# A change to a kernel

A Trainium2 kernel in raw Bass. Each change is traced through the code before it is run; then its result is given, and at the end why.

## The inputs

From the reference program:

~~~python
D_MODEL = 1024
BATCH = 1
SEQ = 256
DEPTH = 2
GRID_W = 64
CTX_LEN = 256
CHUNK = 64
GLA_HEADS = 4
GLA_DK = 64
GLA_DV = 128
GLA_GATE_RANK = 16
GLA_GATE_TAU = 16.0
ATT_Q_HEADS = 8
ATT_KV_HEADS = 2
ATT_HEAD_DIM = 64
ATT_GROUP = ATT_Q_HEADS // ATT_KV_HEADS
ROPE_AXIS_DIM = ATT_HEAD_DIM // 2
ROPE_THETA = 10000.0
Q_BLOCK = 128
HGRN_HEADS = 8
HGRN_DF = 128
HGRN_DV = D_MODEL // HGRN_HEADS
D_FF = ((8 * D_MODEL + 3 * 256 - 1) // (3 * 256)) * 256
EVEN_SIZES = (GLA_HEADS * GLA_DK, GLA_HEADS * GLA_DK, GLA_HEADS * GLA_DV, GLA_HEADS * GLA_DV, 2 * GLA_GATE_RANK,
              ATT_Q_HEADS * ATT_HEAD_DIM, ATT_KV_HEADS * ATT_HEAD_DIM, ATT_KV_HEADS * ATT_HEAD_DIM)
ODD_SIZES = (HGRN_HEADS * HGRN_DF,) * 3 + (HGRN_HEADS * HGRN_DV,) * 2
EVEN_MIX = GLA_HEADS * GLA_DV + ATT_Q_HEADS * ATT_HEAD_DIM
ODD_MIX = HGRN_HEADS * HGRN_DV
N_EVEN = (DEPTH + 1) // 2
N_ODD = DEPTH // 2
EPS = 1e-6
ADA_CHUNKS = 6
H_A = 8
Q_LORA = 256
KV_LORA = 128
NOPE_DIM = 64
def setup_inputs(seed=0):
    out = dict(first_inputs(seed))
    for name, value in second_inputs(seed + 1).items():
        if name != "x":
            out[name + "_2"] = value
    return out
def setup_inputs(seed=0):
    import zlib
    import numpy as np
    out = dict(_drawn_inputs(seed))
    spreads = {}
    factors = {'norm_post_mix': 3.748,
     'norm_pre_ffn': 3.39,
     'norm_post_ffn': 4.23,
     'gla_b_gate': 8.0,
     'gla_out_norm': 5.585,
     'att_q_norm': 8.0,
     'att_k_norm': 8.0,
     'hgrn_lower_bounds': 8.0,
     'hgrn_out_norm': 6.597,
     'norm1_g_2': 8.0,
     'norm2_g_2': 6.705,
     'mla_q_norm_g_2': 8.0,
     'mla_w_uq_2': 4.082,
     'mla_kv_norm_g_2': 8.0,
     'mla_qn_g_2': 8.0,
     'mla_kn_g_2': 8.0,
     's5_a_re_f_2': 64.0,
     's5_a_im_f_2': 59.496,
     's5_b_re_f_2': 64.0,
     's5_b_im_f_2': 64.0,
     's5_c_re_f_2': 64.0,
     's5_c_im_f_2': 64.0,
     's5_log_dt_f_2': 64.0,
     's5_a_re_b_2': 64.0,
     's5_a_im_b_2': 59.832,
     's5_b_re_b_2': 64.0,
     's5_b_im_b_2': 64.0,
     's5_c_re_b_2': 64.0,
     's5_c_im_b_2': 64.0,
     's5_log_dt_b_2': 64.0}
    for name, (base, spread) in spreads.items():
        noise = np.random.default_rng([zlib.crc32(name.encode()), seed]).standard_normal(out[name].shape)
        drawn = base * np.exp(spread * noise) if base else spread * noise
        out[name] = jnp.asarray(drawn.astype(out[name].dtype))
    for name, factor in factors.items():
        out[name] = (out[name] * factor).astype(out[name].dtype)
    return out
~~~

## The kernel

This version passes the check below. Parts that the changes do not touch are left out, as marked.

~~~python
from contextlib import ExitStack
import itertools
import math
import numpy as np
import concourse.bass as bass
from concourse import mybir
F32 = mybir.dt.float32
F32R = mybir.dt.float32r
U8 = mybir.dt.uint8
ALU = mybir.AluOpType
ACT = mybir.ActivationFunctionType
AX = mybir.AxisListType
D = 1024
KT = 8
T = 512
# ... lines 16 to 22 left out
    at = 0
# ... lines 24 to 39 left out
    at = 0
# ... lines 41 to 47 left out
    early, at = at, stay
# ... lines 49 to 53 left out
NSTAY, NEARLY, NLATE = _cst_layout()
# ... lines 55 to 59 left out
    def then_inc(self, sem, step):
        return self
# ... lines 62 to 65 left out
        self.sems, self.n, self.at, self.bank, self.ends = {}, {}, {}, {}, {}
# ... lines 67 to 80 left out
    def __init__(self, p, name, e, core=None, stage="start"):
        self.p, self.E, self.name, self.e, self.stage = p, p.E, name, e, stage
        self.core = {"seen": {}, "table": None, "turn": {}, "free": {}, "frees": {}} if core is None else core
        self.kind = stage.split(".")[-1]
        self.own = None
    def on(self, stage):
        return type(self)(self.p, self.name, self.e, self.core, stage)
# ... lines 88 to 97 left out
        key = (of or self.stage,) + key if key else None
# ... lines 99 to 102 left out
        if key in self.E.at or not self.E.counting:
            self._wait(*self.E.at[key])
        return self.p.ps[self.E.bank[key]] if key in self.E.bank else None
# ... lines 106 to 110 left out
    def fence(self, *stages):
        for (stage, _), (name, n) in list(self.E.ends.items()):
            if stage in stages and not self.E.counting:
                self._wait(name, n)
        self.core["free"], self.core["turn"] = {}, {}
# ... lines 116 to 118 left out
    def mm(self, out, w, x, start, stop):
        if self.e is None:
            return BLANK
        return self.e.matmul(out, w, x, start=start, stop=stop, skip_group_check=True)
    def mm3(self, out, w, x, start, stop):
        for n, (i, j) in enumerate(((0, 1), (0, 0), (1, 0))):
            ins = self.mm(out, w[i], x[j], start and n == 0, stop and n == 2)
        return ins
    def tr(self, out, a):
        if self.e is None:
            return BLANK
        return self.e.transpose(out, a, self.p.c("ident"))
    def take(self, lo=0, hi=8):
        i = lo + self.core["turn"].get((lo, hi), 0) % (hi - lo)
        self.core["turn"][lo, hi] = self.core["turn"].get((lo, hi), 0) + 1
        self.vacant(i)
        return i, self.p.ps[i]
    def vacant(self, i):
        if i in self.core["free"]:
            stage, key = self.core["free"][i]
            self.wait_ge(*key, of=stage)
    def until(self, i, *key):
        self.core["free"][i] = (self.stage, key)
# ... lines 142 to 146 left out
    def add(self, out, a, b):
        return self.tt(out, a, b, ALU.add)
# ... lines 149 to 154 left out
    def stt(self, out, a, s, b, op0, op1):
        return BLANK if self.e is None else self.e.scalar_tensor_tensor(out=out, in0=a, scalar=s, in1=b, op0=op0, op1=op1)
    def copy(self, out, a):
        return BLANK if self.e is None else self.e.tensor_copy(out, a)
    def fill(self, out, value=0.0):
        return BLANK if self.e is None else self.e.memset(out, value)
# ... lines 161 to 169 left out
    def table(self, func):
        t = TABLES.get(func)
        if t and t != self.core["table"]:
            self.core["table"] = t
            if self.e is not None:
                self.e.preload_act_table_set(t)
    def act(self, out, a, func, scale=1.0, bias=0.0, accum=None):
        self.table(func)
        if self.e is None:
            return BLANK
        if accum is None:
            return self.e.activation(out, a, func, bias=bias, scale=scale)
        return self.e.activation(out, a, func, bias=bias, scale=scale, accum_out=accum)
    def copy(self, out, a, scale=None):
        if self.e is None:
            return BLANK
        return self.e.activation(out, a, ACT.Copy) if scale is None else self.e.activation(out, a, ACT.Copy, scale=scale)
class Sp(Engine):
    def dma(self, out, in_):
        return BLANK if self.e is None else self.e.dma_start(out, in_)
    def full(self, name, *key):
        n = self.E.up(name, (self.stage,) + key, 16)
        if self.E.counting:
            self.E.ends[self.stage, name] = (name, n)
        return self.E.sem(name), 16
    def slot_free(self, i):
        for stage, key in self.core["frees"].get(i, ()):
            self.wait_ge(*key, of=stage)
    def slot_until(self, i, *keys):
        self.core["frees"][i] = keys
def together(*gens):
    gens = list(gens)
    while gens:
        for g in list(gens):
            if next(g, "end") == "end":
                gens.remove(g)
def steps(gen, n):
    return itertools.islice(gen, n)
class Program:
    def __init__(self, nc, ctx, io):
        self.nc, self.ctx, self.io = nc, ctx, io
        self.E = Events(nc, ctx)
        sb = lambda n, shape, dt=F32: ctx.enter_context(nc.sbuf_tensor("sb_" + n, shape, dt))
        self.vec = sb("vec", [128, NVEC])
        self.cst = sb("cst", [128, NCST])
# ... lines 215 to 217 left out
        self.SX = sb("SX", [128, 2, KT, 2])
        self.MM = [sb(f"M{i}", [128, 48, 2]) for i in range(2)]
        self.COS = [sb(f"CO{i}", [128, 4, 2, KT]) for i in range(2)]
        self.RW = sb("RW", [128, 512])
        self.RS = sb("RS", [128, T])
        self.RA = sb("RA", [128, 2048])
        self.NW = 22816 - 512 - 160 + 256 + (4228 - NCST)
        self.slots = [sb(f"slot{i}", [128, 4096]) for i in range(2)]
# ... lines 226 to 235 left out
        self.PS = ctx.enter_context(nc.psum_tensor("ps", [128, 8, 512], F32))
        self.ps = [self.PS[:, i, :] for i in range(8)]
    def room(self, at, *shape):
        return shaped(self.R, at, self.NW, shape)
    def room2(self, at, *shape):
        return shaped(self.R2, at, self.NW - 12288, shape)
    def v(self, name, i=0, n=1):
        a, _ = VEC[name]
        return self.vec[:, a + i:a + i + n]
# ... lines 245 to 247 left out
    def eps(self, rows=128):
        return self.v("eps")[0:rows, 0:1]
    def hp(self, k, n):
        return self.HP[:, 0, k, 0:n], self.HP[:, 1, k, 0:n]
    def wp(self, x):
        return self.WP[:, x, 0, :], self.WP[:, x, 1, :]
# ... lines 254 to 267 left out
    def __init__(self, room, at=0, end=None):
        self.room, self.at, self.end = room, at, end
# ... lines 270 to 276 left out
class Start:
# ... lines 278 to 281 left out
        a, _ = VEC["c"]
        self.src = p.vec[:, a:a + 32]
    def sp(self, sp):
        p, io, sp = self.p, self.p.io, sp.on(self.name)
        sp.dma(p.vec[:, :], io["vec"]).then_inc(*sp.full("full_vec", "vec"))
        sp.dma(p.cst[:, 0:256], io["cst"][:, 0:256]).then_inc(*sp.full("full_cst", "cst"))
        sp.dma(p.X[:, :, :], io["xT"]).then_inc(*sp.full("full_x", "x"))
    def act(self, act):
        act = act.on(self.name)
        act.wait_ge("vec")
        act.act(self.e, self.src, ACT.Exp, scale=-1.0).then_inc(*act.sig("exp"))
# ... lines 293 to 299 stand in the diff
        dve.recip(self.r, self.e).then_inc(*dve.sig())
        src4 = self.src.rearrange("p (b w k) -> p b w k", b=2, w=2)
        r4 = self.r.rearrange("p (b w k) -> p b w k", b=2, w=2)
        dve.wait_ge()
        for b, w in itertools.product(range(2), range(2)):
            dve.mul(p.SX[:, b, :, w], src4[:, b, w, :], r4[:, b, w, :]).then_inc(*dve.sig("sx", b, w))
    def pe(self, pe):
        pe.on(self.name).wait_ge("cst")
class Mods:
    def __init__(self, p, n, W, bias, blk, l, pre, post, pre2, post2, pause, bufs, more_bufs=None, kn=2):
        self.p, self.n, self.kn, self.nq = p, n, kn, 8 // kn
        self.W, self.blk, self.l, self.pause = p.io[W][l], blk, l, pause
        self.rows = ((0, 1, pre, 1.0), (1, 2, post, 0.0), (2, 4, pre2, 1.0), (2, 5, post2, 0.0))
        self.bias = VEC[bias][0] + 48 * l
        self.M, self.CO = p.MM[n % 2], p.COS[n % 2]
        self.loads, self.chain = 3 * self.nq, {}
# ... lines 316 to 321 stand in the diff
        s, buf = self.at[g]
        return s, buf.rearrange("p (k n) -> p k n", k=self.kn)
    def load(self, sp, g):
        r, q = divmod(g, self.nq)
        sp = sp.on(self.name(r))
        s, view = self.view(g)
        sp.slot_free(s)
        rows = 128 * self.kn
        src = self.W[rows * q:rows * q + rows, 2048 * r:2048 * r + 2048]
        sp.dma(view, src.rearrange("(k p) n -> p k n", p=128)).then_inc(*sp.full(f"full_slot{s}", "full", q))
        sp.slot_until(s, (self.name(r), ("rows", q)))
    def wait_co(self, e, j):
        e.wait_ge("co", of=self.name(self.rows[j][0]))
# ... lines 335 to 338 left out
    def rows_pe(self, pe, r, q, ks=None):
# ... lines 340 to 344 left out
        view = self.view(self.nq * r + q)[1]
# ... lines 346 to 358 left out
    def pe(self, pe, parts=(0, 1, 2)):
# ... lines 360 to 375 left out
    def act(self, act, parts=(0, 1, 2)):
# ... lines 377 to 385 left out
    def cols_dve(self, dve, r):
        p, M, e = self.p, self.M, dve.on(self.name(r))
        e.wait_ge("turned")
        P = p.ps[7][:, :].rearrange("p (m j x) -> p m j x", m=4, j=4)
        bb = p.vec[:, self.bias + 16 * r:self.bias + 16 * r + 16].rearrange("p (j m) -> p m j", j=4)
# ... lines 391 to 394 left out
        for j, (part, idx, name, one) in enumerate(self.rows):
# ... lines 396 to 404 left out
    def dve(self, dve, parts=(0, 1, 2)):
        for r in parts:
            for _ in range(self.nq * (1 + self.pause) + 2):
                yield
            self.cols_dve(dve, r)
            yield
# ... lines 411 to 413 left out
        self.mods, self.r, self.at = mods, r, 8 * r
# ... lines 415 to 434 left out
class Norm:
    def __init__(self, p, stage, n0, j, shift, mods, x=None, context=None, two=False):
        if context is not None:
            n0 = TC
        self.p, self.stage, self.n0, self.j, self.shift, self.mods = p, stage, n0, j, shift, mods
        self.off = 0 if context is None else TC
        self.x, self.bank = x, 6 if x is None else 0 if x[0] != "odd.res" else 3
# ... lines 442 to 447 stand in the diff
        for _ in self.sums_pe(pe):
            pass
        if self.x is not None and self.x[0] in ("even.res", "ffn0.res", "odd.res", "mla.out", "s5.glu"):
            self.idle_pe(pe)
# ... lines 452 to 454 left out
        for _ in range(7):
# ... lines 456 to 505 left out
    def context_dve(self, dve):
        p, dve = self.p, dve.on(self.stage)
        for _ in range(10):
# ... lines 509 to 511 left out
        for t in range(KT + 1):
# ... lines 513 to 518 left out
            if t:
                hp = p.HP[:, :, t - 1, 0:TC]
# ... lines 521 to 523 left out
    def head_act(self, act, meanwhile=None):
        p, a, rs = self.p, self.s0, self.p.RS[:, self.off:self.off + T - self.n0]
        for t in range(KT):
            if self.x is not None:
                act.wait_ge(*self.x[1:], t, of=self.x[0])
# ... lines 529 to 534 left out
        act.act(rs, rs, ACT.Exp, scale=-0.5).then_inc(*act.sig("rstd"))
    def log_act(self, act, rs, ps):
# ... lines 537 to 542 stand in the diff
            i = act.act(p.H[:, t, a:b], p.H[:, t, a:b], ACT.Identity, scale=sc, bias=sh)
        i.then_inc(*act.sig("h", t))
    def dve(self, dve):
        self.dve_head(dve)
        for t in range(KT):
            self.dve_one(dve, t)
            if t % 2 == 0:
                self.dve_shift(dve, t)
    def dve_head(self, dve):
        dve.wait_ge("sumsq")
        dve.wait_ge("rstd")
    def dve_one(self, dve, t):
        p, n0, o, n = self.p, self.n0, self.off, T - self.n0
# ... lines 556 to 571 stand in the diff
        act.copy(p.HP[:, 0, k, o:o + n], p.H[:, k, n0:T]).then_inc(*act.sig("hi", k))
    def dve_part(self, dve, k):
        p, n0, o, n = self.p, self.n0, self.off, T - self.n0
        dve.wait_ge("h", k)
        dve.wait_ge("hi", k)
        dve.sub(p.HP[:, 1, k, o:o + n], p.H[:, k, n0:T], p.HP[:, 0, k, o:o + n].bitcast(F32)).then_inc(*dve.sig("hp", k))
# ... lines 578 to 620 left out
class ByFour(Norm):
    @staticmethod
    def turned(x):
# ... lines 624 to 626 left out
    def part(self, t, w):
        return self.p.H[:, t, :].rearrange("p (s g n) -> p s g n", s=4, g=2)[:, :, 1 - w]
    def dve_one(self, dve, t):
        p = self.p
        h = p.H[:, t, :].rearrange("p (s n) -> p s n", s=4)
        dve.mul(h, self.turned(p.X[:, t, :]), p.RS[:, :].rearrange("p (s n) -> p s n", s=4)).then_inc(*dve.sig("xn", t))
# ... lines 633 to 647 left out
class Resid:
    def __init__(self, p, name, down, src, n0, j, mods, sq):
        self.p, self.name, self.down, self.src, self.n0, self.j, self.mods, self.sq = p, name, down, src, n0, j, mods, sq
        self.groups = ((0, 1), (2, 3), (4, 5), (6, 7)) if down.add else ((0, 1, 2, 3, 4, 5), (6, 7))
        self.bank = 0 if down.banks is None else 4
        self.late = 6 if n0 == 0 else 8
        self.context = self.ahead = self.proj = self.gap = None
    def amid(self, context, proj):
        self.context, self.proj, self.ahead = context, proj, proj.pieces
# ... lines 657 to 730 left out
    def dve(self, dve):
# ... lines 732 to 745 left out
        for t in range(KT):
            if self.down.add:
                ps = dve.wait_ge("sum", self.down.c, t, of=self.src)[:, 0:n]
# ... lines 749 to 755 left out
        for t in range(KT):
            self.block(dve, t)
# ... lines 758 to 764 stand in the diff
        self.last = [max(x for x, piece in enumerate(self.list) if piece[0] == n) for n in range(len(loads))]
    def sp(self, sp, beside=None, first=0):
        for n in range(first, len(self.loads)):
# ... lines 768 to 770 left out
    def load(self, sp, n):
        s, parts = self.slots[n], self.loads[n][1]
        sp.slot_free(s)
        for m, (view, src) in enumerate(parts):
# ... lines 775 to 784 stand in the diff
                act.wait_ge("used", max(y for y in range(len(self.prior.list)) if y % 4 == x), of=self.prior.name)
            elif self.free is not None:
                self.free(act, x)
            act.copy(self.p.WP[:, x % 4, 0, :], self.p.slots[self.slots[n]][:, c:c + 1024]).then_inc(*act.sig("whi", x))
    def dve_part(self, dve, x):
        if x < len(self.list):
            n, c, _ = self.list[x]
            dve.wait_ge("whi", x)
            dve.sub(self.p.WP[:, x % 4, 1, :], self.p.slots[self.slots[n]][:, c:c + 1024], self.p.WP[:, x % 4, 0, :].bitcast(F32)).then_inc(*dve.sig("w", x))
# ... lines 794 to 805 left out
    def act_ahead(self, act):
        for x in range(len(self.list)):
            if x or not self.four:
                self.act_part(act, x + 3)
            yield x
    def dve_ahead(self, dve, beside=None):
# ... lines 812 to 816 left out
            yield x
# ... lines 818 to 823 stand in the diff
        return kn * D, [(view, W[128 * a:128 * (a + kn), :].rearrange("(k p) n -> p k n", p=128))]
    return [load(a, min(4, k1 - 2 * two - a)) for a in range(k0, k1 - 2 * two, 4)] + [load(a, 2) for a in range(k1 - 2 * two, k1, 2)]
def out_loads(W, order):
    def load(ks):
        part = lambda i: lambda s: s[:, 1024 * i:1024 * i + 1024]
        return 4096, [(part(i), W[128 * k:128 * k + 128, :]) for i, k in enumerate(ks)]
    return [load(order[0:4]), load(order[4:8])]
def four_pe(p, pe, pieces, x, n, u, cols, amid=None):
    bs = []
# ... lines 833 to 854 left out
def tokens4_pe(p, pe, pieces, u, small=None):
    bs = []
# ... lines 857 to 878 left out
def narrow_pe(p, pe, pieces, u, blocks):
    bs = []
# ... lines 881 to 886 left out
        for a, (kind, c0, m, at, _) in enumerate(blocks):
# ... lines 888 to 903 left out
class Small:
    K = 0
    def __init__(self, p, u, load, raw, z, keys, wide, values):
        self.p, self.u, self.load, self.raw, self.z, self.keys, self.wide, self.values = p, u, load, raw, z, keys, wide, values
# ... lines 908 to 936 left out
        b, ps = e.take()
# ... lines 938 to 943 left out
        ps = e.wait_ge("out", u, 0)
# ... lines 945 to 948 left out
        ps = e.wait_ge("out", u, 1)
        e.copy(self.wide, ps[:, :]).then_inc(*e.sig("taken", u, 1))
        ps = e.wait_ge("out", u, 2)
        e.copy(self.z, ps[:, :]).then_inc(*e.sig("taken", u, 2))
    def turned_act(self, e):
        ps = e.wait_ge("turned")
        e.copy(self.values.rearrange("p j x -> p (j x)"), ps[:, :]).then_inc(*e.sig("values"))
class Down:
    def __init__(self, p, c, kt, n, x, bufs, Y, add=False, last=False, resid=None, banks=None):
        self.p, self.c, self.kt, self.n, self.x, self.bufs, self.Y, self.add, self.last, self.resid = p, c, kt, n, x, bufs, Y, add, last, resid
# ... lines 959 to 964 left out
        p, c, last = self.p, self.c, k == self.kt - 1
# ... lines 966 to 989 left out
    def pe(self, pe, pieces, amid=None):
# ... lines 991 to 1008 left out
    def act(self, act, ahead, ready, beside=()):
# ... lines 1010 to 1020 left out
    def dve_part(self, dve, k):
        if k < self.kt:
            hi, lo = self.bufs[k % len(self.bufs)]
            dve.wait_ge("xhi", self.c, k)
            dve.sub(lo, self.x(k), hi.bitcast(F32)).then_inc(*dve.sig("xp", self.c, k))
# ... lines 1026 to 1028 left out
    def dve(self, dve, ahead, beside=()):
# ... lines 1030 to 1050 left out
    def __init__(self, p, n, W, MIX, n0, norm, mods, order, ready, prior=None, free=None, banks=None):
        self.p, self.name, self.n0, self.ready = p, f"{n}.out", n0, ready
        nt = T - n0
        self.pieces = Pieces(p, self.name, out_loads(W, order))
        self.pieces.prior, self.pieces.free = prior, free
# ... lines 1056 to 1075 left out
    def pe(self, pe, k0=0):
        for k in range(k0, KT):
            self.row_pe(pe, k)
        if self.resid:
            self.resid.pe(pe)
    def act(self, act, x0, k0):
        for k in range(KT):
            self.some_act(act, [k] if k >= x0 else [], [k] if k >= k0 else [])
        self.down.end_act(act.on(self.name))
        if self.resid:
            self.resid.act(act)
    def dve(self, dve, x0, k0):
        for k in range(KT):
            self.some_dve(dve, [k] if k >= x0 else [], [k] if k >= k0 else [])
        self.down.end_dve(dve.on(self.name))
        if self.resid:
            self.resid.dve(dve)
class Swiglu:
    def __init__(self, p, l, n0, x, mods, prep=None):
# ... lines 1095 to 1108 left out
        self.parts = list(zip(self.cut, self.cut[1:]))
        loads = []
        for a, b in self.parts:
            loads += [up_load(g) for g in range(a // 2, b // 2)] + down_loads(io["ffn_w_down"][l], a, b, 3 if n0 else 0)
        self.pieces = Pieces(p, self.name, loads)
        self.norm = Norm(p, self.name, n0, 2, 3, mods, x)
# ... lines 1115 to 1140 left out
        pieces = iter(range(len(self.pieces.list)))
# ... lines 1142 to 1152 left out
        ahead = self.pieces.act_ahead(e)
# ... lines 1154 to 1182 left out
        ahead = self.pieces.dve_ahead(e, self.prep)
# ... lines 1184 to 1205 left out
class Squared:
    def __init__(self, p, l, n0, x, mods, prep=None):
# ... lines 1208 to 1214 left out
        def up_load(g):
            view = lambda s: s[:, :].rearrange("p (k n) -> p k n", k=KT)
            return 4096, [(view, io["mlp_w1_2"][l][:, 512 * g:512 * g + 512].rearrange("(k p) n -> p k n", p=128))]
        self.parts = list(zip(self.cut, self.cut[1:]))
        loads = []
        for a, b in self.parts:
            loads += [up_load(g) for g in range(a // 4, b // 4)] + down_loads(io["mlp_w2_2"][l], a, b)
        self.pieces = Pieces(p, self.name, loads)
        self.norm = Norm(p, self.name, n0, 2, 3, mods, x, two=n0 == 0)
# ... lines 1224 to 1237 left out
        pieces = iter(range(len(self.pieces.list)))
# ... lines 1239 to 1242 left out
    def act(self, act):
        n, e = self.n, act.on(self.name)
        self.norm.flow_act(e, self.pieces)
        ahead = self.pieces.act_ahead(e)
        for c, (a, b) in enumerate(self.parts):
            ready = lambda e, k, a=a: e.wait_ge("squared", a + k)
# ... lines 1249 to 1259 left out
    def dve(self, dve):
# ... lines 1261 to 1264 left out
        ahead = self.pieces.dve_ahead(e, self.prep)
# ... lines 1266 to 1273 left out
    def pool(self, pool):
        e = pool.on(self.name)
        self.norm.pool(e)
        for c, (a, b) in enumerate(self.parts):
            for f in range(a, b):
                x = self.G[:, f - a, :]
# ... lines 1280 to 1286 stand in the diff
        self.norm = Norm(p, name, 0, 0, 0, mods, x, context)
        self.gates = None
    def sp(self, sp, first=0):
        self.pieces.sp(sp.on(self.name), None, first)
    def pe(self, e):
        p = self.p
        if not self.early and self.norm.context is None:
            self.norm.pe(e)
        pieces = iter(range(len(self.pieces.list)))
# ... lines 1296 to 1302 stand in the diff
                tokens4_pe(p, e, pieces, u, turn)
            elif kind == "small":
                small = outs
                small.pe(e, pieces)
            elif kind == "narrow":
                narrow_pe(p, e, pieces, u, outs)
            else:
# ... lines 1310 to 1315 stand in the diff
            e.core["free"][t] = (resid.name, ("gated", t))
        e.core["turn"][0, 8] = 4
        self.first = self.context_first_pe(e)
        for _ in steps(self.first, 2):
            pass
    def context_first_pe(self, e):
        p = self.p
        bs = [e.take() for _ in range(4)]
# ... lines 1324 to 1333 left out
        for k in range(KT):
            y = k // 2
            e.wait_ge("hp", k)
            for a, (b, ps) in enumerate(bs):
# ... lines 1338 to 1340 left out
                if k == KT - 1:
                    i.then_inc(*e.sig("out", 0, a, bank=b))
                    e.until(b, "taken", 0, a)
            if k == KT - 1:
                e.E.at[e.stage, "used", y] = e.E.at[e.stage, "out", 0, 3]
# ... lines 1346 to 1365 stand in the diff
                small.act(e)
# ... lines 1367 to 1373 left out
            for a, out in enumerate(outs):
                ps = e.wait_ge("out", u, a)
                if kind == "narrow":
                    rows, _, m, at, dst = out
                    i = e.copy(dst, ps[:, 0:m] if rows == "tokens" else ps[at:m, :])
                else:
                    dst, func, scale = out
# ... lines 1381 to 1399 stand in the diff
            for n in range(4):
                self.gates.gates_dve(e, n)
                for _ in steps(beside, 4):
                    pass
        for _ in beside:
            pass
class Levels:
    def __init__(self, p, tag, before, q, ks, F, c0, nc, scale, heads, bufs, lo, hi, ready):
        self.p, self.tag, self.before, self.q, self.ks, self.F, self.c0, self.nc = p, tag, before, q, ks, F, c0, nc
        self.scale, self.heads, self.bufs, self.lo, self.hi, self.ready = scale, heads, bufs, lo, hi, ready
        self.late = (hi - lo) >= 2 * len(heads)
        self.N = len(LEVELS)
    def diagonal_pe(self, pe):
        nc, c0, tag = self.nc, self.c0, self.tag
        self.ready(pe)
        for h, (pb, sz, P, dg) in enumerate(self.heads):
# ... lines 1416 to 1422 left out
    def products_pe(self, pe, m):
        nc, tag = self.nc, self.tag
        E, U, V = self.bufs[m % 2]
        pe.wait_ge("U", tag, m)
        pe.wait_ge("V", tag, m)
        bs = [pe.take(self.lo, self.hi) for _ in self.heads]
# ... lines 1429 to 1436 left out
    def pe(self, pe):
        self.diagonal_pe(pe)
        for n in range(self.N + 2):
            if 1 <= n <= self.N:
                self.products_pe(pe, n - 1)
            yield
    def used(self, e, m):
        e.wait_ge("prod", self.tag, m, len(self.heads) - 1)
    def decay_act(self, act, n):
        E = self.bufs[n % 2][0]
        act.wait_ge("split", self.tag, n)
        act.act(E, E, ACT.Exp, scale=self.scale).then_inc(*act.sig("E", self.tag, n))
    def act(self, act):
        for n in range(self.N + 2):
            if n < self.N:
                self.decay_act(act, n)
            yield
    def keys_pool(self, pool, m):
        tag, nc, c0, nz = self.tag, self.nc, self.c0, self.N
        E, U, V = self.bufs[m % 2]
# ... lines 1457 to 1475 left out
        for h, (pb, sz, P, dg) in enumerate(self.heads):
# ... lines 1477 to 1484 left out
        for h, (pb, sz, P, dg) in enumerate(self.heads):
# ... lines 1486 to 1490 left out
    def split_dve(self, dve, n):
        tag, nc, c0, nz = self.tag, self.nc, self.c0, self.N
        L = LEVELS[n]
        E = self.bufs[n % 2][0]
# ... lines 1495 to 1500 left out
        F = self.F
        both = lambda x, step, w: bass.AP(x.tensor, x.offset, [list(x.ap[0]), [step, 2], [2 * L, 64 * nc // L], w])
# ... lines 1503 to 1507 left out
    def queries_dve(self, dve, m):
        E, U, V = self.bufs[m % 2]
# ... lines 1510 to 1531 left out
class Across:
# ... lines 1533 to 1538 left out
    def keys_dve(self, dve):
# ... lines 1540 to 1544 left out
        for s in range(2):
            w, x, e = self.W[s], self.W[2 + s], self.W[4 + s]
            K = lambda c: w[:, 128 * c:128 * c + 128]
# ... lines 1548 to 1694 left out
    def pe(self, pe):
        pe.wait_ge("osq", self.tag)
        b, ps = pe.take(self.lo, self.hi) if self.hi else (self.lo, self.p.ps[self.lo])
        pe.mm(ps[:, self.sums], self.p.c("ones"), self.tmp[1], True, True).then_inc(*pe.sig("osum", self.tag, bank=b))
        if self.hi:
            pe.until(b, "oln", self.tag)
    def act(self, act, *key):
        self.square(act, *key)
        self.root(act)
# ... lines 1704 to 1712 left out
    def dve(self, dve, *key):
        ps = dve.wait_ge(*key)
        dve.wait_ge("or", self.tag)
        dve.mul(self.dst, ps[:, 0:self.n], self.tmp[0]).then_inc(*dve.sig("onorm", self.tag))
        dve.wait_ge()
        dve.stt(self.dst, self.dst, self.gain, self.og, ALU.mult, ALU.mult).then_inc(*dve.sig("o", self.tag))
class RmsHeads:
# ... lines 1720 to 1722 left out
    def pe(self, pe):
        K = self.K
        pe.wait_ge("hsq", self.tag)
        b, ps = pe.take(self.lo, self.hi)
        pe.mm(ps[0:K, 0:self.n], self.p.c(self.mat, K, 0, K), self.sq[0:K], True, True).then_inc(*pe.sig("hsum", self.tag, bank=b))
        pe.until(b, "hln", self.tag)
    def square(self, act):
        act.act(self.sq[0:self.K], self.x, ACT.Square).then_inc(*act.sig("hsq", self.tag))
    def root(self, act):
        K = self.K
# ... lines 1733 to 1736 left out
    def act(self, act):
        self.square(act)
        self.root(act)
    def dve(self, dve):
        dve.wait_ge("hr", self.tag)
        dve.stt(self.x, self.x, self.gain, self.r[0:self.K], ALU.mult, ALU.mult).then_inc(*dve.sig("hn", self.tag))
class Rope:
# ... lines 1744 to 1746 left out
    def pe(self, pe):
        K = self.K
        b, ps = pe.take(self.lo, self.hi)
        pe.mm(ps[0:K, 0:TC], self.p.c(self.mat, K, 0, K), self.x, True, True).then_inc(*pe.sig("rot", self.tag, bank=b))
        pe.until(b, "rsin", self.tag)
# ... lines 1752 to 1759 left out
class Attend:
# ... lines 1761 to 1846 left out
    def norms(self, dve, u):
        tag, st = self.tag, self.st
        nk = self.units[u][1]
        P = st["P"][u % 2][:, :, 0:nk]
# ... lines 1851 to 1866 left out
class Even:
    LAG = 2
    ITEMS = {0: (0, 1), 2: (2,), 4: (3,), 5: (4,), 8: (5,)}
    def __init__(self, p, mods, next_mods, before, params):
        self.p, self.mods, self.more, self.before, self.params = p, mods, next_mods, before, params
        io = p.io
        W = io["even_w_in"][0]
# ... lines 1874 to 1879 left out
        view = lambda s: s[:, :].rearrange("p (k n) -> p k n", k=KT)
        rows = "(k p) n -> p k n"
        cut = lambda c, n: lambda s: view(s)[:, :, c:c + n]
# ... lines 1883 to 1895 stand in the diff
        self.m = p.room(top, 7, 128)
        low = Place(p.room, 2048, 8192)
# ... lines 1898 to 1906 left out
        room = p.slots[sa]
# ... lines 1908 to 1936 left out
        self.out = OutProj(p, "even", io["even_w_out"][0], p.H, 0, True, mods, order,
                           lambda e, k: e.wait_ge(*done[order[k]][1], of=done[order[k]][0]), free=self.place_free)
    def diag(self, si, off):
        v = self.p.slots[si][:, off:off + 128]
# ... lines 1941 to 1947 stand in the diff
        e.dma(p.cst[:, 256:NEARLY], p.io["cst"][:, 256:NEARLY]).then_inc(*e.full("full_late", "late"))
# ... lines 1949 to 1953 left out
        e.dma(self.m, p.io["msk"]).then_inc(*e.full("full_m", "late_m"))
# ... lines 1955 to 1972 left out
    HALVE, FIRST, VALUES = 0, (2, 9), (8, 15)
# ... lines 1974 to 2078 left out
    def square_act(self, act, n):
        if n >= 2:
            act.wait_ge("hsum", n - 2)
        else:
            act.wait_ge("gates", 1, n, of="even.in")
# ... lines 2084 to 2087 left out
    def rope_dve(self, dve, n):
        dve.wait_ge("hn", n)
# ... lines 2090 to 2096 stand in the diff
        for s in range(self.steps):
# ... lines 2098 to 2131 left out
        A.banks_until(a)
        pe.on(self.more.name(2)).until(7, "cols")
# ... lines 2134 to 2140 stand in the diff
        for s in range(self.steps):
            t, t1, t2, n, n1 = self.unit(s), self.unit(s - 1), self.unit(s - 2), self.item(s), self.item(s - 1)
# ... lines 2143 to 2161 left out
            if s >= self.steps - 3:
                self.out.some_act(act, *self.EARLY[s - self.steps + 3])
# ... lines 2164 to 2170 stand in the diff
        dve.fence("even.in")
        g, a, A = dve.on("even.gla"), dve.on("even.att"), self.attend
# ... lines 2173 to 2208 left out
class Odd:
    def __init__(self, p, mods, next_mods, before):
        self.p, self.mods, self.more, self.before = p, mods, next_mods, before
        W = self.W = p.io["odd_w_in"][0]
# ... lines 2213 to 2230 left out
        for h in range(8):
# ... lines 2232 to 2235 left out
            ready = lambda e, h=h: self.ready(e, h)
# ... lines 2237 to 2247 left out
    def ready(self, e, h):
        e.wait_ge("K", h, 1, of="odd.proj")
# ... lines 2250 to 3046 left out
    def room(self, t, tab, small):
        self.t = [t[:, 512 * i:512 * i + 512] for i in range(2)]
        self.C, self.A = (x.rearrange("p (i q n) -> p i q n", i=2, q=16) for x in (tab[:, 0:512], tab[:, 512:768]))
        self.small = small
# ... lines 3051 to 3071 left out
    def load_half(self, e, fh, n):
        src = self.p.io["s5m"][self.d][2 * n:2 * n + 2, :, 16 * fh:16 * fh + 16, :]
        e.dma(self.src.rearrange("p (i q x) -> p i q x", i=2, q=16), src.rearrange("i p q x -> p i q x")).then_inc(*e.full("full_prep", "src", fh, n))
# ... lines 3075 to 3113 left out
    def dve(self, x):
        while self.dve_done < self.due(x):
            self.dve_done += 1
            next(self.dve_work)
# ... lines 3118 to 3164 left out
class S5:
# ... lines 3166 to 3427 left out
    def collect_dve(self, e, u):
        for f in range(4):
            F = 4 * (u - 2) + f
# ... lines 3431 to 3517 left out
    def dve(self, dve):
# ... lines 3519 to 3541 left out
        for g in range(4):
            for y in range(4 * g, 4 * g + 4):
                self.pieces.dve_part(e, y + 3)
            for x in (2 * g, 2 * g + 1):
# ... lines 3546 to 3550 left out
                e.stt(X, self.O[:, x, :], self.mods.CO[:, 1, 0, x:x + 1], X, ALU.mult, ALU.add).then_inc(*e.sig("x", x))
        self.then.dve_first(dve)
    def pool(self, pool):
# ... lines 3554 to 3557 left out
        self.norm.pool(pool.on("s5.in"))
# ... lines 3559 to 3587 stand in the diff
    def __init__(self, p, before):
        self.p, self.before = p, before
    def sp(self, sp):
        e = sp.on("end.store")
        for a in range(0, KT, 2):
            e.wait_ge("y", 0, a + 1, of=self.before)
            e.dma(self.p.io["outX"][:, a:a + 2], self.p.X[:, a:a + 2, TC:T]).then_inc(*e.full("stored", "out", a))
        e.wait_ge("out", KT - 2)
def constants():
# ... lines 3597 to 3640 left out
    co, si = np.ones((128, 256), f4), np.zeros((128, 256), f4)
# ... lines 3642 to 3711 left out
def build(nc, shapes):
    io = {}
    for name, (shape, dt) in shapes.items():
        io[name] = nc.dram_tensor(name, shape, dt, kind="ExternalInput").ap()
    io["outX"] = nc.dram_tensor("outX", (128, KT, TC), F32, kind="ExternalOutput").ap()
# ... lines 3717 to 3796 left out
~~~

## The check

Each version is built for the chip and then run in the instruction-level simulator with its race detector on. The run must end, and the outputs must be finite and agree with the reference within bounds. A version can fail by a data race, a semaphore race, a deadlock, NaN or inf, wrong values, a read of memory that it has not written, or a refusal by the build. The simulator fills memory that was never written with NaN and refuses most reads of bytes that still belong to an earlier tile. The race detector takes semaphore waits and drains, with what follows from them, as order. Queue order serves between TensorE's matmuls and transposes, except in the row-tile case below; on another engine it does not order a compute instruction's write after an earlier compute instruction's read, whatever the distance. It also counts as data races, when nothing orders them, two engines on one PSUM bank and 32-partition quadrant, reads included; two matmuls from different row tiles of one tiling mode into one bank and quadrant; and two Pool instructions in which different Q7 cores both read or both write the same 16 partitions, the cores being counted from each operand's start partition. A wait on an engine's compute instruction covers its earlier compute instructions. Most reads of SBUF or PSUM bytes last written under another tensor's name are refused, padding included.

## Change 1, to the kernel above

~~~diff
--- before.py
+++ after.py
@@ -293,7 +293,8 @@
     def dve(self, dve):
         p, dve = self.p, dve.on(self.name)
         dve.wait_ge("vec")
-        dve.fill(p.ps[7][:, :]).then_inc(*dve.sig("rw"))
+        for b in (5, 7):
+            dve.fill(p.ps[b][:, 0:128]).then_inc(*dve.sig("rw", b))
         dve.wait_ge("exp")
         dve.ts(self.e, self.e, 1.0, ALU.add).then_inc(*dve.sig())
         dve.wait_ge()
@@ -316,6 +317,66 @@
         self.at = [bufs[g % len(bufs)] if g < 4 or more_bufs is None else more_bufs[g % len(more_bufs)] for g in range(self.loads)]
     def name(self, r):
         return f"{self.n}.{r}.mods"
+    def load_cols(self, sp, L):
+        sp = sp.on(self.name(0))
+        if L == 0:
+            sp.slot_free(1)
+        parts = self.col_bufs[L]
+        n = KT // len(parts)
+        for m, z in enumerate(parts):
+            view = z.rearrange("p (k n) -> p k n", n=512)
+            for i in range(2):
+                c = 1024 * i + 256 * L
+                src = self.W[128 * n * m:128 * n * (m + 1), c:c + 256].rearrange("(k p) n -> p k n", p=128)
+                end = m == len(parts) - 1 and i == 1
+                sp.dma(view[:, :, 256 * i:256 * i + 256], src).then_inc(*sp.full(f"full_cols{L}", *("full", L) if end else ("full", L, m, i)))
+        if L == 0:
+            sp.slot_until(1, (self.name(0), ("rows", 0)))
+    def col_rows_pe(self, pe, L):
+        p, e = self.p, pe.on(self.name(0))
+        if L == 0:
+            pe.on(Start.name).wait_ge("sx", 1, 1)
+        e.wait_ge("full", L)
+        if L >= 2:
+            e.wait_ge("copied", L - 2)
+        n = KT // len(self.col_bufs[L])
+        b = (7, 5)[L % 2]
+        for k in range(KT):
+            view = self.col_bufs[L][k // n].rearrange("p (k n) -> p k n", n=512)
+            for j in range(4):
+                i = e.mm(p.ps[b][32 * j:32 * j + 2, 0:128], p.SX[:, self.blk, k, :], view[:, k % n, 128 * j:128 * j + 128], k == 0, k == KT - 1)
+        i.then_inc(*e.sig("rows", L))
+        e.until(b, "copied", L)
+    def col_turn_pe(self, pe, L):
+        p, e = self.p, pe.on(self.name(0))
+        e.wait_ge("copied", L)
+        b = (4, 6)[L % 2]
+        e.vacant(b)
+        e.tr(p.ps[b][:, 0:128], p.RW[:, 128 * L:128 * L + 128]).then_inc(*e.sig("turned", L))
+        e.until(b, "cols", L)
+        if L == 3:
+            e.E.at[e.stage, "turned"] = e.E.at[e.stage, "turned", 3]
+    def col_copy_act(self, act, L):
+        p, e = self.p, act.on(self.name(0))
+        e.wait_ge("rows", L)
+        e.copy(p.RW[:, 128 * L:128 * L + 128], p.ps[(7, 5)[L % 2]][:, 0:128]).then_inc(*e.sig("copied", L))
+    def col_coeffs_dve(self, dve, L):
+        p, M, e = self.p, self.M, dve.on(self.name(0))
+        e.wait_ge("turned", L)
+        f = slice(2 * L, 2 * L + 2)
+        P = p.ps[(4, 6)[L % 2]][:, 0:128].rearrange("p (i m x) -> p i m x", i=2, m=2)
+        bb = p.vec[:, self.bias:self.bias + 16].rearrange("p (i t) -> p i t", i=2)
+        for w in range(2):
+            i = e.add(M[:, 0:16, w].rearrange("p (i t) -> p i t", i=2)[:, :, f], P[:, :, :, w], bb[:, :, f])
+        i.then_inc(*e.sig("cols", L))
+        e.wait_ge()
+        (j, idx, name, one), = [(j, idx, name, one) for j, (part, idx, name, one) in enumerate(self.rows) if part == 0]
+        for w in range(2):
+            i = e.stt(self.CO[:, j, w, f], M[:, 8 * idx + 2 * L:8 * idx + 2 * L + 2, w], one, p.v(name, 8 * self.l + 2 * L, 2), ALU.add, ALU.mult)
+        i.then_inc(*e.sig("co", L))
+        if L == 3:
+            for key in ("cols", "co"):
+                e.E.at[e.stage, key] = e.E.at[e.stage, key, 3]
     def names(self, *parts):
         return tuple(self.name(r) for r in parts)
     def view(self, g):
@@ -442,6 +503,11 @@
         self.context, self.two, self.gap = context, two, None
         self.s0 = n0
         self.first = p.room(11264, T)
+    def ready(self, e, t):
+        if self.x is None:
+            e.wait_ge("co", t // 2, of=self.mods.name(0))
+        else:
+            self.mods.wait_co(e, self.j)
     def coeffs(self, t, w):
         return self.mods.CO[:, self.j, w, t:t + 1], self.mods.M[:, 8 * self.shift + t, w:w + 1]
     def pe(self, pe):
@@ -537,6 +603,8 @@
         return act.act(rs, ps, ACT.Ln, scale=1.0 / D, bias=self.p.eps())
     def act_shift(self, act, t):
         p, n0 = self.p, self.n0
+        if self.x is None:
+            self.ready(act, t)
         act.wait_ge("xn", t)
         for w, a, b in halves(n0):
             sc, sh = self.coeffs(t, w)
@@ -556,16 +624,12 @@
         dve.mul(p.H[:, t, n0:T], p.X[:, t, n0:T], p.RS[:, o:o + n]).then_inc(*dve.sig("xn", t))
     def dve_shift(self, dve, t):
         p, n0 = self.p, self.n0
-        self.mods.wait_co(dve, self.j)
+        self.ready(dve, t)
         dve.wait_ge("xn", t)
         for w, a, b in halves(n0):
             sc, sh = self.coeffs(t, w)
             i = dve.ts(p.H[:, t, a:b], p.H[:, t, a:b], sc, ALU.mult, sh, ALU.add)
         i.then_inc(*dve.sig("h", t))
-    def early_dve(self, dve):
-        self.dve_head(dve)
-        for t in range(KT):
-            self.dve_one(dve, t)
     def act_part(self, act, k):
         p, n0, o, n = self.p, self.n0, self.off, T - self.n0
         act.wait_ge("h", k)
@@ -758,7 +822,7 @@
 class Pieces:
     def __init__(self, p, name, loads, slots=None):
         self.p, self.name, self.loads, self.list, self.prior, self.free = p, name, loads, [], None, None
-        self.begun, self.four, self.also = False, False, {}
+        self.begun, self.four, self.also, self.halved = False, False, {}, False
         self.slots = [n % 2 for n in range(len(loads))] if slots is None else slots
         for n, (size, _) in enumerate(loads):
             self.list += [(n, c, c + 1024 >= size) for c in range(0, size, 1024)]
@@ -775,10 +839,17 @@
             key = ("load", n) if m == len(parts) - 1 else ("load", n, m)
             sp.dma(view(self.p.slots[s]), src).then_inc(*sp.full(f"full_slot{s}", *key))
         sp.slot_until(s, (sp.stage, ("w", 1 if self.four and n == 0 else self.last[n])), *self.also.get(n, ()))
+    def load_half(self, sp, n, m):
+        s, (view, src) = self.slots[n], self.loads[n][1][m]
+        if m == 0:
+            sp.slot_free(s)
+        sp.dma(view(self.p.slots[s]), src).then_inc(*sp.full(f"full_half{m}", *("load", n) if m else ("load", n, 0)))
+        if m:
+            sp.slot_until(s, (sp.stage, ("w", self.last[n])))
     def act_part(self, act, x):
         if x < len(self.list):
             n, c, _ = self.list[x]
-            act.wait_ge("load", n)
+            act.wait_ge(*("load", n, 0) if self.halved and n == 0 and c < 2048 else ("load", n))
             if x >= 4:
                 act.wait_ge("used", x - 4)
             elif self.prior is not None:
@@ -818,6 +889,9 @@
 def block_load(W, c0):
     view = lambda s: s[:, :].rearrange("p (k n) -> p k n", k=KT)
     return 4096, [(view, W[:, c0:c0 + 512].rearrange("(k p) n -> p k n", p=128))]
+def half_loads(W, c0):
+    view = lambda m: lambda s: s[:, 2048 * m:2048 * m + 2048].rearrange("p (k n) -> p k n", n=512)
+    return 4096, [(view(m), W[512 * m:512 * m + 512, c0:c0 + 512].rearrange("(k p) n -> p k n", p=128)) for m in range(2)]
 def down_loads(W, k0, k1, two=0):
     def load(a, kn):
         view = lambda s: s[:, 0:kn * D].rearrange("p (k n) -> p k n", k=kn)
@@ -1280,7 +1354,6 @@
                 e.wait_ge("taken", f // 4, f % 4)
                 e.mul(x, x, x).then_inc(*e.sig("squared", f))
 class Projections:
-    FIRST = (0, 2, 4)
     def __init__(self, p, name, loads, mods, outs, x=None, context=None):
         self.p, self.name, self.outs, self.early = p, name, outs, x is None
         self.pieces = Pieces(p, name, loads)
@@ -1296,7 +1369,9 @@
         small = None
         for u, (kind, outs) in enumerate(self.outs):
             turn = small if small is not None and u == small.u + 1 else None
-            if u == 0 and self.norm.context is not None:
+            if u == 0 and self.early:
+                self.first_pe(e, pieces)
+            elif u == 0 and self.norm.context is not None:
                 at_once(self.first)
                 at_once(steps(pieces, 4))
             elif kind == "tokens":
@@ -1310,6 +1385,32 @@
                 four_pe(p, e, pieces, lambda k: p.hp(k, T), T, u, lambda a, k: 512 * k + 128 * a, turn)
             if self.gates is not None and small is not None and u == small.u + 1:
                 self.gates.logits_pe(e)
+    def first_pe(self, e, pieces):
+        p, mods = self.p, self.norm.mods
+        bs = [e.take() for _ in range(4)]
+        for k in range(KT):
+            if k % 2 == 0:
+                y = next(pieces)
+                e.wait_ge("w", y)
+                w = p.wp(y % 4)
+            if k == 2:
+                mods.col_rows_pe(e, 2)
+            if k == 3:
+                mods.col_turn_pe(e, 2)
+                mods.col_rows_pe(e, 3)
+            if k == 4:
+                mods.col_turn_pe(e, 3)
+            e.wait_ge("hp", k)
+            for a, (b, ps) in enumerate(bs):
+                c = 512 * (k % 2) + 128 * a
+                i = e.mm3(ps[:, :], [z[:, c:c + 128] for z in w], p.hp(k, T), k == 0, k == KT - 1)
+                if k == KT - 1:
+                    i.then_inc(*e.sig("out", 0, a, bank=b))
+                    e.until(b, "taken", 0, a)
+            if k == KT - 1:
+                e.E.at[e.stage, "used", y] = e.E.at[e.stage, "out", 0, 3]
+            elif k % 2 == 1:
+                i.then_inc(*e.sig("used", y))
     def begin_pe(self, pe, resid):
         e = pe.on(self.name)
         for t in range(4, 8):
@@ -1346,20 +1447,26 @@
             elif k % 2 == 1:
                 i.then_inc(*e.sig("used", y))
     def act(self, e):
+        ahead = self.pieces.act_ahead(e)
         if self.early:
-            self.norm.mods.wait_co(e, self.norm.j)
+            mods = self.norm.mods
+            mods.col_copy_act(e, 0)
             for t in range(KT):
                 if t % 2 == 1:
                     self.norm.act_shift(e, t)
-                if t in self.FIRST:
-                    self.pieces.act_part(e, self.FIRST.index(t))
                 self.norm.act_part(e, t)
+                if t in (0, 2, 4):
+                    mods.col_copy_act(e, t // 2 + 1)
+                if t == 1:
+                    self.pieces.act_part(e, 2)
+                if t == 3:
+                    next(ahead)
+            e.fence(*self.before)
         else:
             self.norm.flow_act(e, self.pieces)
-        ahead = self.pieces.act_ahead(e)
         small = None
         for u, (kind, outs) in enumerate(self.outs):
-            for _ in range(4):
+            for _ in range(3 if self.early and u == 0 else 4):
                 next(ahead)
             if kind == "small":
                 small = outs
@@ -1381,19 +1488,24 @@
                     i = e.act(dst, ps[:, :], func, scale=scale)
                 i.then_inc(*e.sig("taken", u, a))
     def dve(self, e, beside=()):
+        ahead = self.pieces.dve_ahead(e)
         if self.early:
-            self.norm.dve_shift(e, 0)
-            self.norm.dve_shift(e, 2)
             for t in range(KT):
-                if t in self.FIRST:
-                    self.pieces.dve_part(e, self.FIRST.index(t))
+                if t % 2 == 0:
+                    self.norm.mods.col_coeffs_dve(e, t // 2)
+                    self.norm.dve_shift(e, t)
+                    for n in (t + 2, t + 3):
+                        if n < KT:
+                            self.norm.dve_one(e, n)
                 self.norm.dve_part(e, t)
-                if t % 2 == 0 and t + 4 < KT:
-                    self.norm.dve_shift(e, t + 4)
+                if t == 1:
+                    self.pieces.dve_part(e, 2)
+                if t == 3:
+                    next(ahead)
         else:
             self.norm.flow_dve(e, self.pieces)
         beside = iter(beside)
-        for x in self.pieces.dve_ahead(e):
+        for x in ahead:
             next(beside, None)
             next(beside, None)
         if self.gates is not None:
@@ -1883,13 +1995,13 @@
         small = [(cut(0, 256), W[:, 2080:2336].rearrange(rows, p=128)), (cut(256, 32), W[:, 1536:1568].rearrange(rows, p=128))]
         self.small = Small(p, 2, 2, lambda k: view(p.slots[0])[:, k, 256:288], self.z, kk, self.vg[:, 0, :], va)
         self.proj = Projections(
-            p, "even.in", [block_load(W, 1568), block_load(W, 0), (4096, small)] + [block_load(W, c0) for c0 in (1024, 512)], mods,
+            p, "even.in", [half_loads(W, 1568), block_load(W, 0), (4096, small)] + [block_load(W, c0) for c0 in (1024, 512)], mods,
             [("features", [(self.aq[:, m, :], ACT.Copy, 1.0) for m in range(4)]),
              ("features", [(q[:, 0, :], ACT.Copy, 0.125), (q[:, 1, :], ACT.Copy, 0.125), (k[:, 0, :], ACT.Copy, 1.0), (k[:, 1, :], ACT.Copy, 1.0)]),
              ("small", self.small),
              ("features", [(self.og[:, m, :], ACT.Silu, 1.0) for m in range(4)]),
              ("tokens", [(self.vg[:, j, :], ACT.Copy, 1.0) for j in range(4)])])
-        self.proj.gates = self
+        self.proj.gates, self.proj.before, self.proj.pieces.halved = self, before, True
         self.proj.pieces.also[2] = (("even.in", ("out", 2, 2)),)
         top = place.at
         assert top == S5Params.ROOM
@@ -1941,7 +2053,7 @@
         return bass.AP(v.tensor, v.offset, [list(v.ap[0]), [640, 4], [1, 128]])
     def sp(self, sp):
         p, e = self.p, sp.on("even.in")
-        for n in range(3):
+        for n in range(1, 3):
             self.proj.pieces.load(e, n)
         e.fence(*self.before)
         e.dma(self.gw, p.io["gla_gw"]).then_inc(*e.full("full_gw", "late_gw"))
@@ -2090,7 +2202,6 @@
         self.items[n][1].dve(dve)
     def pe(self, pe):
         e = pe.on("even.in")
-        e.fence(*self.before)
         self.proj.pe(e)
         pe.fence("even.in")
         g, a, A = pe.on("even.gla"), pe.on("even.att"), self.attend
@@ -2134,7 +2245,6 @@
         self.out.pe(pe)
     def act(self, act):
         e = act.on("even.in")
-        e.fence(*self.before)
         self.proj.act(e)
         act.fence("even.in")
         g, a, A = act.on("even.gla"), act.on("even.att"), self.attend
@@ -2164,7 +2274,6 @@
         self.out.act(act, 3, 5)
     def dve(self, dve):
         e = dve.on("even.in")
-        e.fence(*self.before)
         self.proj.dve(e, self.params.tables(dve))
         e.wait_ge("late_m")
         e.copy(self.p.msk[:, :, :], self.m).then_inc(*e.sig("msk"))
@@ -3559,29 +3668,45 @@
         pool.on("s5.in").fence(*self.before)
 class First:
     def __init__(self, p, mods, even, params):
-        self.start, self.mods, self.norm, self.params = Start(p), mods, even.proj.norm, params
+        self.start, self.mods, self.params = Start(p), mods, params
+        self.norm, self.pieces = even.proj.norm, even.proj.pieces
+        mods.col_bufs = [[p.slots[1][:, :]], [p.room(12352, 4096)], [p.RA[:, :], p.room(8192, 2048)],
+                         [p.room(16448, 2048), p.cst[:, NEARLY:NEARLY + 2048]]]
     def sp(self, sp):
         self.params.load_sp(sp)
         self.start.sp(sp)
-        for g in range(4):
-            self.mods.load(sp, g)
+        e = sp.on(self.norm.stage)
+        for L in range(4):
+            self.mods.load_cols(sp, L)
+            if L < 2:
+                self.pieces.load_half(e, 0, L)
         self.params.store_sp(sp)
     def pe(self, pe):
         self.start.pe(pe)
         self.norm.pe(pe.on(self.norm.stage))
-        together(self.mods.pe(pe, (0,)))
+        for L in range(2):
+            self.mods.col_rows_pe(pe, L)
+            self.mods.col_turn_pe(pe, L)
+    def early_act(self, e):
+        e.on(Start.name).wait_ge("sx", 1, 1)
+        for x in range(2):
+            self.pieces.act_part(e, x)
+        e.table(ACT.Ln)
     def act(self, act):
         self.start.act(act)
         self.params.act(act)
         act.on(Start.name).wait_ge("x")
-        self.norm.head_act(act.on(self.norm.stage))
-        together(self.mods.act(act, (0,)))
+        self.norm.head_act(act.on(self.norm.stage), self.early_act)
     def dve(self, dve):
         self.start.dve(dve)
         self.params.dve(dve)
+        e = dve.on(self.norm.stage)
+        for x in range(2):
+            self.pieces.dve_part(e, x)
         dve.on(Start.name).wait_ge("x")
-        self.norm.early_dve(dve.on(self.norm.stage))
-        together(self.mods.dve(dve, (0,)))
+        self.norm.dve_head(e)
+        for t in range(2):
+            self.norm.dve_one(e, t)
     def pool(self, pool):
         pass
 class Last:
~~~

### Trace

**Step 1. Inventory, in diff order.**
- `Start.dve`: the fill of all of bank 7 becomes fills of `[:, 0:128]` in banks 5 and 7, keys `("rw", b)`.
- `Mods`: new `load_cols`, `col_rows_pe`, `col_turn_pe`, `col_copy_act`, `col_coeffs_dve`. Rows use banks 7/5, turns banks 4/6, with `RW` columns 128L and semaphores `full_cols0..3`.
- `Norm`: `ready` picks `("co", t // 2)`; it is used by `act_shift` and `dve_shift`; `early_dve` is removed.
- `Pieces`: `halved`, `load_half`, semaphores `full_half0/1`; `half_loads`.
- `Projections`: `first_pe`; new act and dve orders; `before` fenced only on act. `FIRST` removed.
- `Even`: SP loads `range(1, 3)`; fences removed from pe, act and dve.
- `First`: `col_bufs`, new load order, `early_act`, early weight pieces.

**Step 2. Fill and row matmuls.** Do the matmuls follow the fills? PE waits `("sx", 1, 1)`, a DVE instruction later than both fills, and a wait covers an engine's earlier ones. For L=0, k=0, j=0..3 the outputs are `ps[7][32j:32j+2, 0:128]`, in four quadrants. `start` at k=0 clears bits per bank and quadrant, so the four interleaved groups do not disturb each other. K is 128 throughout, so there is one row tile. `col_copy_act` reads all 128 partitions of columns 0:128: two rows per quadrant from PE, the rest from the fill. Turns go to 4 and 6, so the zeros survive for L=2 and 3.

Could a later mods round read bank 7 columns 128:512 where nothing was written? `first_pe` takes banks 0..3, and unit 1 takes 4..7 and writes `[128, 512]` there. The later rounds printed belong to the stages after `even.in`, so the bank is fully written. The readers of a bare "rw" key, if any, are in left-out lines.

**Step 3. Index arithmetic.** The buffer has 512 columns: half i holds source columns `1024*i + 256*L`. Block j is i=j//2, m=j%2. After the transpose, column 32j+w is chunk i, tile 2L+m, matching `"p (i m x)"` with x=32. The destination is `M[:, 8i+2L+m, w]` and the bias index is 8i+2L+m. At L=3, f=6:8 and the source ends at 1024i+1024. `CO` takes idx 1: `M[:, 8+2L : 10+2L, w]` plus 1, times `p.v(name, 8l+2L, 2)`. The `e.wait_ge()` between orders the DVE read after write. Each operand shape agrees: [128,2,2] for the add, [128,2] for the stt, with one PSUM input.

**Step 4. DMA counts.** L=0 and 1 have one part and two DMAs, so `("full", L)` is 32. L=2 and 3 have two parts of 4 k-tiles, four DMAs, value 64. Each semaphore serves only that load, so the final total needs every DMA. `full_half0` gives 16 for columns 0:2048, read by x=0,1 (`c < 2048`); x=2,3 wait for `("load", 0)`, the second half. Slot 0 is released by `("w", 3)`, slot 1 by `("rows", 0)`, which `col_rows_pe` signals.

**Step 5. Is there a cycle?**
- PE rows 0, turn 0 (needs copied 0), rows 1, turn 1 (needs copied 1).
- ACT copies 0 first, then part 0 (h 0, from DVE after turned 0), then copy 1. PE has issued rows 1 before its wait for copied 1.
- PE k=2: w 1, rows 2 (needs copied 0), hp 2. Before ACT reaches copy 2 it needs h 2, which needs co 1 and turned 1. Those exist.
- PE k=3: turn 2 (copied 2), rows 3 (copied 1), then hp 3. DVE at t=4 needs turned 2, before any PE wait for hp 4.
- ACT copy 3 at t=4 needs h 4 and rows 3; PE k=4 waits w 2, made at t=1, then turn 3. DVE t=6 needs turned 3, and on PE turn 3 comes before the wait for hp 4. No cycle.
- `dve_one` runs 0,1 in `First`, then 2,3, 4,5, 6,7, always before the matching shift; `act_shift(3)` finds xn 3 and co 1.

**Step 6. Piece counts.** Parts 0,1 run in `First`, 2 at t=1, and 3 by `next(ahead)` at t=3. Then three more in unit 0 give 4,5,6, the same total as before. `used 0` is signalled at k=1, `used 1` at k=3, `used 2` at k=5, and `used 3` is aliased to `out 0 3`.

**Step 7. Banks.** Rows 2 on bank 7 wait copied 0, rows 3 on bank 5 wait copied 1. Turn 2 on bank 4 waits cols 0 through `vacant`; turn 3 on bank 6 waits cols 1. Turn 1 on bank 6 follows the norm's Ln read: it waits copied 1, issued on ACT after that Ln. Unit 1 takes 4..7 with `free` entries cols 2, copied 3, cols 3, copied 2. Removing PE's fence keeps `First`'s entries cols 0 and cols 1 alive for turns 2 and 3, which is what is needed.

**Step 8. Removed DVE and ACT fences.** Does DVE write room memory too early? Its first `beside` step follows `dve_part` of piece 4, since x=0 was consumed at t=3. Piece 4 waits `whi 4`, which ACT issues after `e.fence(*self.before)`. So `params.tables` still follows the fenced stages. ACT's feature copies into the room also come after the fence. The fence needs at most DVE's co 3 and the param stores, neither waiting on ACT's later work.

Before the fence, ACT and DVE now write WP, HP and H. If WP shares bytes with `Start`'s scratch, `early_act` waits sx 1 1, and DVE's low part follows through `whi`, so DVE's own earlier read is ordered too. Whether parameter scratch lies in WP or HP is in left-out lines.

**Step 9. Column buffers.** Buffers: room 12352..16448, room 8192..10240, room 16448..18496, RA, slot 1 and the `cst` tail. They are disjoint from each other and from `first` at 11264..11776. The later `cst` load printed ends at NEARLY and follows the SP fence. The length of the `cst` tail, and what `Start` and the parameters occupy, are not printed. DVE, having waited turned 3, is past every PE read of these buffers.

**Step 10. Aliases.** `"turned"`, `"cols"` and `"co"` without index point at L=3, the last on their engines, so `wait_co` and later rounds cover all four. The form of the `meanwhile` call is left out; the parameter existed already.

**Step 11. Weighing.** No printed line shows a fault. The riskiest new access is the early write of WP before any fence, closed by `e.on(Start.name).wait_ge("sx", 1, 1)`. Next comes `params.tables` on DVE, closed by piece 4's `whi` behind the ACT fence. The remaining risk is layout in unseen lines, where a data race would be the likeliest failure. The forecast is a pass.

Verdict before the run: it passes the check (chance of passing: 72 in 100).

### Result

The version passed the check. It also gave the right result on a Trainium2 chip.

## Why change 1 passed

A near version failed with a data race:

~~~text
PsumBankConflict: PSUM bank conflict (core 0): PE WRITE(ps) and the earlier DVE READ(ps) both use PSUM bank 7, partitions 0-31, and nothing orders them: the earlier instruction is DVE instruction #87 and engine PE is only synchronized with DVE instructions through #21.
Prior Instruction I-18283 : DVE TensorTensor out=[dt.float32@sb_M0_set+1:[[96, 128], [16, 2], [2, 2]]] in=[dt.float32@ps_set+3841:[[4096, 128], [32, 4]], dt.float32@sb_vec_set+32:[[392, 128], [8, 2], [1, 2]]] op=AluOpType.add  update:S[mods_dve]++1
[cut]
~~~

From that version to this one (the hunks that bear on the fault; one other is left out):

~~~diff
--- before.py
+++ after.py
@@ -339,19 +340,19 @@
         if L >= 2:
             e.wait_ge("copied", L - 2)
-        at = 128 * (L % 2)
         n = KT // len(self.col_bufs[L])
+        b = (7, 5)[L % 2]
         for k in range(KT):
             view = self.col_bufs[L][k // n].rearrange("p (k n) -> p k n", n=512)
             for j in range(4):
-                i = e.mm(p.ps[7][32 * j:32 * j + 2, at:at + 128], p.SX[:, self.blk, k, :], view[:, k % n, 128 * j:128 * j + 128], k == 0, k == KT - 1)
+                i = e.mm(p.ps[b][32 * j:32 * j + 2, 0:128], p.SX[:, self.blk, k, :], view[:, k % n, 128 * j:128 * j + 128], k == 0, k == KT - 1)
         i.then_inc(*e.sig("rows", L))
+        e.until(b, "copied", L)
     def col_turn_pe(self, pe, L):
         p, e = self.p, pe.on(self.name(0))
         e.wait_ge("copied", L)
-        if L >= 2:
-            e.wait_ge("cols", L - 2)
-        at = 256 + 128 * (L % 2)
-        e.tr(p.ps[7][:, at:at + 128], p.RW[:, 128 * L:128 * L + 128]).then_inc(*e.sig("turned", L))
-        e.until(7, "cols", 3)
+        b = (4, 6)[L % 2]
+        e.vacant(b)
+        e.tr(p.ps[b][:, 0:128], p.RW[:, 128 * L:128 * L + 128]).then_inc(*e.sig("turned", L))
+        e.until(b, "cols", L)
         if L == 3:
             e.E.at[e.stage, "turned"] = e.E.at[e.stage, "turned", 3]
@@ -359,11 +360,10 @@
         p, e = self.p, act.on(self.name(0))
         e.wait_ge("rows", L)
-        at = 128 * (L % 2)
-        e.copy(p.RW[:, 128 * L:128 * L + 128], p.ps[7][:, at:at + 128]).then_inc(*e.sig("copied", L))
+        e.copy(p.RW[:, 128 * L:128 * L + 128], p.ps[(7, 5)[L % 2]][:, 0:128]).then_inc(*e.sig("copied", L))
     def col_coeffs_dve(self, dve, L):
         p, M, e = self.p, self.M, dve.on(self.name(0))
         e.wait_ge("turned", L)
-        at, f = 256 + 128 * (L % 2), slice(2 * L, 2 * L + 2)
-        P = p.ps[7][:, at:at + 128].rearrange("p (i m x) -> p i m x", i=2, m=2)
+        f = slice(2 * L, 2 * L + 2)
+        P = p.ps[(4, 6)[L % 2]][:, 0:128].rearrange("p (i m x) -> p i m x", i=2, m=2)
         bb = p.vec[:, self.bias:self.bias + 16].rearrange("p (i t) -> p i t", i=2)
         for w in range(2):
~~~

The easiest place to break was the overlap of `col_rows_pe` on PE with `col_coeffs_dve` on DVE. `First.pe` issues rows 1 straight after turn 0, and rows 1 waits only for `("full", 1)`, not for `cols`.

In the near version rows and turns all sat in bank 7. The DVE read in the message starts at `ps_set+3841`, which is 7·512 + 256 + 1. With the output at `sb_M0_set+1`, it is the L=0, w=1 add. The PE write is not named; it is likely rows 1 at columns 128:256. Disjoint columns do not help: the PSUM page and the message count bank and 32-partition quadrant.

Now `b = (7, 5)[L % 2]` gives rows banks 7 and 5, read only by ACT copies, while `b = (4, 6)[L % 2]` gives turns banks 4 and 6, read by DVE. Reuse is ordered: rows 2 and 3 wait for `("copied", L - 2)`, and `e.vacant(b)` makes turns 2 and 3 wait for cols 0 and 1. The `until` entries order the later `take` of banks 4..7. The fills of banks 5 and 7 precede rows through `("sx", 1, 1)`.

The trace in hindsight. The forecast was right. Step 7 decided it, with step 2 for the fills; its four `free` entries (cols 2, copied 3, cols 3, copied 2) recount correctly. It never set rows 1 against DVE's read of turn 0, the pair that matters most; the separate banks close it. Step 11 ranks the early write of WP as the riskiest new access; the near run does not bear that ranking out, since what broke there was a PE write beside DVE's read of the same bank. The DMA totals 32 and 64, the pieces 4, 5, 6 and the buffer ranges hold. Step 8's bound on the ACT fence and the scratch layout, and step 9's `cst` tail, rested on left-out lines; the pass settles those doubts for the checker.

To carry over. When a PSUM round is split so that one engine reads a piece while TensorE writes the next, check each write against every other engine's open read by bank and quadrant, not by columns, starting with the pair that has no wait between them.
